# A change to a kernel

A Trainium2 kernel in raw Bass. Each change is traced through the code before it is run; then its result is given, and at the end why.

## The inputs

From the reference program:

~~~python
D_MODEL = 1024
BATCH = 1
SEQ = 256
DEPTH = 2
HEAD_DIM = 64
SB_HEADS = D_MODEL // 256
SB_WIDTH = SB_HEADS * HEAD_DIM
CV_WIDTH = D_MODEL // 4
CV_KERNEL = 31
DL_HEADS = D_MODEL // 128
DL_WIDTH = DL_HEADS * HEAD_DIM
MIX_WIDTH = SB_WIDTH + CV_WIDTH + DL_WIDTH
IN_WIDTH = 3 * SB_WIDTH + 2 * CV_WIDTH + 3 * DL_WIDTH
DL_PATTERN = ((128, 1), (512, 4), (2048, 16))
BLOCK = 128
ROPE_THETA = 10000.0
N_MEM = 256
X_HEADS = 4
X_HEAD_DIM = D_MODEL // X_HEADS
D_FF = 2816
FFN_KERNEL = 3
EPS = 1e-6
kernel_name = 'hybrid_stickbreak_conformer_dilated'
_drawn_inputs = setup_inputs
def setup_inputs(seed: int = 0) -> dict:
    key = jax.random.key(seed)
    ks = jax.random.split(key, 32)
    f32 = jnp.float32
    def dense(k, shape, fan_in):
        return jax.random.normal(k, shape, f32) * (fan_in ** -0.5)
    def gain(k, shape):
        return 1.0 + 0.02 * jax.random.normal(k, shape, f32)
    def bias(k, shape):
        return 0.02 * jax.random.normal(k, shape, f32)
    offset = jax.random.randint(ks[2], (BATCH, 1), 0, 1024, dtype=jnp.int32)
    positions = (offset + jnp.arange(SEQ, dtype=jnp.int32)[None, :]).astype(jnp.int32)
    return {
        'x': jax.random.normal(ks[0], (BATCH, SEQ, D_MODEL), f32),
        'mem': jax.random.normal(ks[1], (BATCH, N_MEM, D_MODEL), f32),
        'positions': positions,
        'mix_norm_pre': gain(ks[3], (DEPTH, D_MODEL)),
        'w_in': dense(ks[4], (DEPTH, D_MODEL, IN_WIDTH), D_MODEL),
        'cv_w': dense(ks[5], (DEPTH, CV_KERNEL, CV_WIDTH), CV_KERNEL),
        'cv_b': bias(ks[6], (DEPTH, CV_WIDTH)),
        'cv_ln_g': gain(ks[7], (DEPTH, CV_WIDTH)),
        'cv_ln_b': bias(ks[8], (DEPTH, CV_WIDTH)),
        'cv_pw_w': dense(ks[9], (DEPTH, CV_WIDTH, CV_WIDTH), CV_WIDTH),
        'cv_pw_b': bias(ks[10], (DEPTH, CV_WIDTH)),
        'w_out': dense(ks[11], (DEPTH, MIX_WIDTH, D_MODEL), MIX_WIDTH),
        'mix_norm_post': gain(ks[12], (DEPTH, D_MODEL)),
        'x_norm_pre': gain(ks[13], (DEPTH, D_MODEL)),
        'mem_norm': gain(ks[14], (DEPTH, D_MODEL)),
        'x_wq': dense(ks[15], (DEPTH, D_MODEL, D_MODEL), D_MODEL),
        'x_wk': dense(ks[16], (DEPTH, D_MODEL, D_MODEL), D_MODEL),
        'x_wv': dense(ks[17], (DEPTH, D_MODEL, D_MODEL), D_MODEL),
        'x_wo': dense(ks[18], (DEPTH, D_MODEL, D_MODEL), D_MODEL),
        'x_norm_post': gain(ks[19], (DEPTH, D_MODEL)),
        'ffn_norm_pre': gain(ks[20], (DEPTH, D_MODEL)),
        'ffn_w_up': dense(ks[21], (DEPTH, D_MODEL, 2 * D_FF), D_MODEL),
        'ffn_conv_w': dense(ks[22], (DEPTH, FFN_KERNEL, 2 * D_FF), FFN_KERNEL),
        'ffn_conv_b': bias(ks[23], (DEPTH, 2 * D_FF)),
        'ffn_w_down': dense(ks[24], (DEPTH, D_FF, D_MODEL), D_FF),
        'ffn_norm_post': gain(ks[25], (DEPTH, D_MODEL)),
    }
def setup_inputs(seed=0):
    import zlib
    import numpy as np
    out = dict(_drawn_inputs(seed))
    spreads = {}
    factors = {'cv_ln_g': 3.689,
     'cv_ln_b': 4.655,
     'mix_norm_post': 2.884,
     'x_norm_pre': 3.329,
     'x_norm_post': 3.29,
     'ffn_norm_pre': 2.988,
     'ffn_conv_b': 2.858,
     'ffn_norm_post': 4.114,
     'cv_pw_b': 2.975}
    for name, (base, spread) in spreads.items():
        noise = np.random.default_rng([zlib.crc32(name.encode()), seed]).standard_normal(out[name].shape)
        drawn = base * np.exp(spread * noise) if base else spread * noise
        out[name] = jnp.asarray(drawn.astype(out[name].dtype))
    for name, factor in factors.items():
        out[name] = (out[name] * factor).astype(out[name].dtype)
    return out
~~~

## The kernel

This version passes the check below. Parts that the changes do not touch are left out, as marked.

~~~python
from contextlib import ExitStack
import numpy as np
import concourse.bass as bass
from concourse import mybir
F32 = mybir.dt.float32
F32R = mybir.dt.float32r
BF16 = mybir.dt.bfloat16
I32 = mybir.dt.int32
ACT = mybir.ActivationFunctionType
ALU = mybir.AluOpType
AX_X = mybir.AxisListType.X
P = 128
DEPTH = 2
D = 1024
SEQ = 256
TOK = SEQ // P
KC = D // P
HD = 64
SB_W, CV_W, DL_W = 256, 256, 512
# ... lines 20 to 23 left out
X_HEADS = 4
EPS = 1e-6
NT = 512
HALF = HD // 2
UNITS = 2
GW = UNITS * NT
PER_TILE = KC // UNITS
# ... lines 31 to 33 left out
G_IN = G_WK0 + PER_TILE
G_DLQ, G_CV, G_DLK, G_DLV, G_SBQK, G_SBV = (G_IN + i * PER_TILE for i in range(6))
# ... lines 36 to 39 left out
G_XQ = G_WV1 + PER_TILE
G_XO = G_XQ + 2 * PER_TILE
G_UP = G_XO + 2 * PER_TILE
G_DOWN = G_UP + UP_TILES * PER_TILE
GROUPS = G_DOWN + 2 * DOWN_GROUPS
RING = 4
AHEAD = RING - 1
# ... lines 47 to 67 left out
AW = 3 * P
CC_ID = 0
CC_FRQ = CC_ID + P
CC_TRI = CC_FRQ + HALF
CC_ONE = CC_TRI + P
CC_SB = CC_ONE + P
CC_NEG = CC_SB + 2 * AW
CC_MUL = CC_NEG + AW
CC = CC_MUL + AW
MEM_G, MIX_PRE, MIX_POST, X_PRE, X_POST, FFN_PRE, FFN_POST = range(7)
class Chain:
    def __init__(self, engine, sem):
        self.engine, self.sem, self.n = engine, sem, 0
    def link(self, instruction):
        self.n += 1
        instruction.then_inc(self.sem, 1)
        self.engine.wait_ge(self.sem, self.n)
# ... lines 85 to 87 left out
    def __init__(self, sem, per_layer, before=0, unit=1):
        self.sem, self.per_layer, self.before, self.unit = sem, per_layer, before, unit
    def at(self, layer, n):
        return (layer * self.per_layer + (self.before + n)) * self.unit
def hybrid_trunk(nc, x, mem, pos, consts, gains, params, pw, stream, out):
    with ExitStack() as ctx:
        def sb(name, cols, dt=F32):
            return ctx.enter_context(nc.sbuf_tensor(name, [P, cols], dt))
        def signal(name, per_layer, before=0, unit=1):
            return Signal(ctx.enter_context(nc.semaphore(name)), per_layer, before, unit)
# ... lines 98 to 116 left out
        oT_hi = sb("oT_hi", KC * SEQ, F32R)
        oT_lo = sb("oT_lo", KC * SEQ, F32R)
# ... lines 119 to 127 left out
        V_hi = xT[:, 0:TOK * D]
# ... lines 129 to 132 left out
        cst = sb("cst", CC)
# ... lines 134 to 149 left out
        zs, sp, tt = (sb_a[:, i * 2 * AW:(i + 1) * 2 * AW] for i in range(3))
# ... lines 151 to 159 left out
        sbT = part(4 * SEQ).rearrange("p (c n) -> p c n", c=4)
# ... lines 161 to 185 left out
        acc2 = [ctx.enter_context(nc.psum_tensor(f"acc{s}", [P, TOK, NT], F32)) for s in range(2)]
        accs = [[a[:, t] for t in range(TOK)] for a in acc2]
        psA = ctx.enter_context(nc.psum_tensor("psAB", [P, 2, NT], F32))
        psAB = [psA[:, 0], psA[:, 1]]
        psC = ctx.enter_context(nc.psum_tensor("psCD", [P, 2, NT], F32))
        psCD = [psC[:, 0], psC[:, 1]]
# ... lines 192 to 197 left out
            return up_pair(j, n // 2)[:, n % 2]
# ... lines 199 to 204 stand in the diff
        gain_rows = arena[0:KC, 4 * D + NT + 3 * P:4 * D + NT + 4 * P]
# ... lines 206 to 211 stand in the diff
        tri = signs[:, 0:P]
        ones = signs[:, P:2 * P]
        sbmask = cst[:, CC_SB:CC_SB + 2 * AW]
        negm = cst[:, CC_NEG:CC_NEG + AW]
        mult = cst[:, CC_MUL:CC_MUL + AW]
# ... lines 217 to 219 left out
        w_used = signal("w_used", GROUPS, before=RING)
        mem0_in = signal("mem0_in", 0, before=1, unit=16)
        mem1_in = signal("mem1_in", 0, before=1, unit=16)
        head_in = signal("head_in", 0, before=1, unit=16)
# ... lines 224 to 231 left out
        gain0_cols = signal("gain0_cols", 0, before=1)
        diag_set = signal("diag_set", 0, before=TOK)
# ... lines 234 to 240 stand in the diff
        gpost_in = signal("gpost_in", 3, before=1, unit=16)
# ... lines 242 to 244 left out
        mem_sq = signal("mem_sq", 0, before=TOK)
# ... lines 246 to 254 left out
        h_sq = signal("h_sq", 3 * 2 * TOK)
# ... lines 256 to 258 left out
        xt_tr = signal("xt_tr", 3 * 2 * TOK)
        xt_hi = signal("xt_hi", 3 * 2 * TOK)
        xt_lo = signal("xt_lo", 3 * 2 * TOK)
# ... lines 262 to 286 left out
        sbT_in = signal("sbT_in", 2)
# ... lines 288 to 297 left out
        zs_ready = signal("zs_ready", 2)
# ... lines 299 to 326 left out
        xo_hi = signal("xo_hi", X_HEADS)
        xo_lo = signal("xo_lo", X_HEADS)
# ... lines 329 to 338 left out
        dve_chain = ctx.enter_context(nc.semaphore("dve_chain"))
        act_chain = ctx.enter_context(nc.semaphore("act_chain"))
        out_done = signal("out_done", 0, before=2 * TOK, unit=16)
        def st(i, n=1):
            return stat[:, i:i + n]
        S_HSQ, S_HMS, S_HRS, S_H0, S_YSQ, S_YMS, S_YRS, S_Y0, S_POW = 0, 4, 6, 8, 10, 14, 16, 18, 20
        S_MX, S_NB, S_DEN, S_RDEN = 24, 32, 40, 48
# ... lines 346 to 355 stand in the diff
            return v[:, 0:TOK * D].rearrange("p (m n) -> p m n", m=2)[:, :, hd * 2 * P:(hd + 1) * 2 * P]
# ... lines 357 to 389 left out
        def _(pool):
# ... lines 391 to 400 left out
            def before_sub_layer(l, i, t):
                pool.wait_ge(h_ms.sem, h_ms.at(l, TOK * i + t + 1))
                rsqrt(S_HRS + t, S_HMS + t).then_inc(h_rs.sem, 1)
            pool.dma_start(posi[:, :], pos).then_inc(pos_in.sem, 16)
            for l in range(DEPTH):
# ... lines 406 to 415 stand in the diff
            for l in range(DEPTH):
                def turn(i):
                    for t in range(TOK):
                        pool.wait_ge(y_ms.sem, y_ms.at(l, TOK * i + t + 1))
                        rsqrt(S_YRS + t, S_YMS + t).then_inc(y_rs.sem, 1)
                        if not ends(l, i):
                            before_sub_layer(l, i + 1, t)
                if l:
# ... lines 424 to 431 stand in the diff
                gain(gpre, gpre_in, l, X_PRE)
# ... lines 433 to 453 left out
        def _(act):
            own = Chain(act, act_chain)
            def memory_base(t):
                for b in range(2):
                    act.wait_ge(mt_tr.sem, 2 * t + b + 1)
                    act.activation(memn[:, t * D + b * NT:t * D + (b + 1) * NT], psCD[b], ACT.Copy).then_inc(mt_base.sem, 1)
            def memory_hi(l, t, n0=0):
                for b in range(2):
                    act.wait_ge(mt_scaled.sem, mt_scaled.at(l, n0 + 2 * t + b + 1))
                    act.activation(chunks(mT_hi, b, t), blocks(mem_scaled(t, b)), ACT.Copy).then_inc(mt_hi.sem, 1)
            def split_group(l, g):
                s = g % RING
                act.wait_ge(raw_in[s].sem, raw_in[s].at(l, g // RING + 1))
                act.wait_ge(w_used.sem, w_used.at(l, used_before(g)))
                act.activation(home(g)[0], raw[:, s * GW:(s + 1) * GW], ACT.Copy).then_inc(w_hi.sem, 1)
            def squares_h(l, i, t):
                for n in range(2):
                    cols = slice(t * D + n * NT, t * D + (n + 1) * NT)
# ... lines 472 to 507 stand in the diff
                    upto = min(upto, GROUPS * (DEPTH - l) - 1)
                    for g in range(split_to[0], upto + 1):
                        split_group(l, g)
                    split_to[0] = max(split_to[0], upto + 1)
# ... lines 512 to 514 left out
                def squares_first(bank_set, g_end):
                    act.wait_ge(w_used.sem, w_used.at(l, g_end))
# ... lines 517 to 558 left out
                def transposed_in(dst, src, g_end, arrived):
                    act.wait_ge(w_used.sem, w_used.at(l, g_end))
                    for b in range(2):
                        act.activation(dst[:, b * 2 * SEQ:(b + 1) * 2 * SEQ], src[b], ACT.Copy).then_inc(arrived.sem, 1)
# ... lines 563 to 601 left out
                def keep_hi(c):
                    act.wait_ge(sp_ready.sem, sp_ready.at(l, c + 1))
                    act.activation(sp_hi[:, :], sp, ACT.Copy).then_inc(sp_hi_in.sem, 1)
# ... lines 605 to 607 left out
                g_wk0, g_dlq, g_cv = first_groups(l)
                if l:
                    input_hi(0, 0)
                    split(6)
                    transposed_in(KT[:, 0:4 * SEQ], psAB, g_wk0 + PER_TILE, KT_in)
                    split(g_dlq + PER_TILE - 1)
                    input_hi(0, 1)
# ... lines 615 to 621 stand in the diff
                    memory_base(1)
                    split(g_cv + PER_TILE + 1)
                    memory_hi(0, 1, -2 * TOK)
                split(g_cv + PER_TILE - 1 + AHEAD)
# ... lines 626 to 628 left out
                act.wait_ge(w_used.sem, w_used.at(l, g_cv + PER_TILE))
                def columns(dst, ready, arrived):
                    for t in range(TOK):
                        act.wait_ge(ready.sem, ready.at(l, t + 1))
                        act.activation(dst[:, :, t * P:(t + 1) * P], blocks(psCD[t]), ACT.Copy).then_inc(arrived.sem, 1)
                if l:
                    act.activation(sig, accs[1][1][:, :], ACT.Sigmoid).then_inc(cv_sig.sem, 1)
# ... lines 636 to 657 left out
                for t in range(TOK):
                    if not l:
                        act.wait_ge(h_rs.sem, t + 1)
                    act.activation(dlv[:, t * NT:(t + 1) * NT], accs[1][t][:, :], ACT.Copy,
                                   scale=1.0 if l else st(S_HRS + t)).then_inc(dlv_in.sem, 1)
# ... lines 663 to 671 left out
                split(G_SBQK + 3 + AHEAD)
# ... lines 673 to 675 left out
                exp_pair(3)
# ... lines 677 to 684 stand in the diff
                split(G_SBV + 1 + AHEAD)
                keep_hi(0)
                act.wait_ge(w_used.sem, w_used.at(l, G_SBV + PER_TILE // 2))
                for t in range(TOK):
                    rows_t = slice(t * SB_W, (t + 1) * SB_W)
                    e = act.activation(sbv[:, rows_t], accs[1][0][:, rows_t], ACT.Copy, scale=1.0 if l else st(S_HRS + t))
# ... lines 691 to 735 left out
                def xp_columns(hd):
                    act.wait_ge(xp_tr.sem, xp_tr.at(l, hd + 1))
                    if hd:
                        act.wait_ge(xo_done.sem, xo_done.at(l, hd))
                    act.activation(xpT_hi[:, :], psCD[0][:, :], ACT.Copy).then_inc(xpT_in.sem, 1)
                def values_hi(hd):
                    act.wait_ge(V_in.sem, V_in.at(l, 2 * TOK))
                    act.wait_ge(w_used.sem, w_used.at(l, G_XQ + PER_TILE + 2))
# ... lines 744 to 750 stand in the diff
                    act.activation(mT_hi[:, cols], KT[:, cols], ACT.Copy).then_inc(k_hi.sem, 1)
# ... lines 752 to 754 left out
                for t in range(TOK):
                    act.wait_ge(rows_tr.sem, rows_tr.at(l, t + 1))
                    act.activation(by_chunk(qT_hi)[:, 0:4, t * P:(t + 1) * P], blocks(psCD[t]), ACT.Copy).then_inc(qT_in.sem, 1)
# ... lines 758 to 762 left out
                def queries_hi(b, done, n):
                    act.wait_ge(done.sem, done.at(l, n))
                    act.activation(qT_hi[:, (4 + 2 * b) * SEQ:(6 + 2 * b) * SEQ], accs[1][b][:, :],
                                   ACT.Copy).then_inc(qT_in.sem, 1)
                queries_hi(0, q_half, 1)
                xp_columns(0)
# ... lines 769 to 776 stand in the diff
                split(G_XO + AHEAD)
                split(G_XO + 2 + AHEAD)
                crossed_hi(2)
                xp_columns(3)
                split(G_XO + 4 + AHEAD)
# ... lines 782 to 843 left out
        def _(dve):
            own = Chain(dve, dve_chain)
            dve.memset(ones0, 1.0).then_inc(ones_set.sem, 1)
            tiny = lambda c: st(c, TOK)
            def split_group(l, g):
                s = g % RING
                cols = slice(s * GW, (s + 1) * GW)
                dve.wait_ge(w_hi.sem, w_hi.at(l, g + 1))
                hi, lo = home(g)
                dve.tensor_tensor(lo, raw[:, cols], hi.bitcast(F32), ALU.subtract).then_inc(w_lo.sem, 1)
# ... lines 854 to 883 left out
            def memory_scale(t):
                rows = slice(t * D, (t + 1) * D)
                dve.wait_ge(mem_rs.sem, mem_rs.at(0, t - TOK + 1))
                dve.tensor_scalar(xn[:, rows], memn[:, rows], st(S_MRS + t), None, ALU.mult).then_inc(mg_done.sem, 1)
            def memory_gain(l, t):
                for b in range(2):
                    dve.wait_ge(mt_base.sem, 2 * t + b + 1)
                    cols = mem_cols[:, l * KC + 4 * b:l * KC + 4 * b + 4].unsqueeze(2).to_broadcast([P, 4, P])
                    dve.tensor_tensor(blocks(mem_scaled(t, b)), blocks(memn[:, t * D + b * NT:t * D + (b + 1) * NT]), cols,
                                      ALU.mult).then_inc(mt_scaled.sem, 1)
# ... lines 894 to 898 left out
            def norm_input(l, i, t):
                dve.wait_ge(h_sq.sem, h_sq.at(l, 2 * TOK * i + 2 * t + 1))
                own.link(dve.tensor_scalar(st(S_H0 + t), st(S_HSQ + 2 * t), 1.0 / D, EPS, ALU.mult, ALU.add))
                dve.wait_ge(h_sq.sem, h_sq.at(l, 2 * TOK * i + 2 * (t + 1)))
                dve.scalar_tensor_tensor(st(S_HMS + t), st(S_HSQ + 2 * t + 1), 1.0 / D, st(S_H0 + t),
                                         ALU.mult, ALU.add).then_inc(h_ms.sem, 1)
            def norm_scale(l, i, t, n_gain):
                dve.wait_ge(gpre_in.sem, gpre_in.at(l, n_gain))
                dve.wait_ge(h_rs.sem, h_rs.at(l, TOK * i + t + 1))
                for n in range(2):
# ... lines 909 to 918 stand in the diff
            def roots_diagonal(t):
                dve.wait_ge(head_in.sem, 16)
                dve.wait_ge(h_rs.sem, t + 1)
                dve.tensor_scalar(diag[:, t * P:(t + 1) * P], ident, st(S_HRS + t), None,
                                  ALU.mult).then_inc(diag_set.sem, 1)
            def first_angles_scaled():
                dve.wait_ge(trig_ready.sem, 1)
                for t in range(TOK):
                    cols = slice(2 * t * HALF, 2 * (t + 1) * HALF)
                    own.link(dve.tensor_scalar(trig0[:, cols], trig[:, cols], st(S_HRS + t), None, ALU.mult))
# ... lines 929 to 944 stand in the diff
                    upto = min(upto, GROUPS * (DEPTH - l) - 1)
                    for g in range(split_to[0], upto + 1):
                        split_group(l, g)
                    split_to[0] = max(split_to[0], upto + 1)
                def input_lo(i, t):
                    for b in range(2):
                        dve.wait_ge(xt_hi.sem, xt_hi.at(l, 2 * TOK * i + 2 * t + b + 1))
                        dve.tensor_tensor(x_chunks(1, b, t), blocks(psCD[b]),
                                          x_chunks(0, b, t).bitcast(F32), ALU.subtract).then_inc(xt_lo.sem, 1)
# ... lines 954 to 1086 left out
                def conv_taps(lo, hi):
                    for j in range(lo, hi):
                        for c in range(2):
# ... lines 1090 to 1093 left out
                            else:
                                dve.wait_ge(own.sem, own.n - (0 if j == CV_K - 1 and c else 1))
                            e = dve.scalar_tensor_tensor(acc, src, w, acc, ALU.mult, ALU.add)
                            if j < CV_K - 1:
                                own.n += 1
                                e.then_inc(own.sem, 1)
                            else:
                                e.then_inc(conv_done.sem, 1)
# ... lines 1102 to 1109 stand in the diff
                def keep_lo(c):
                    dve.wait_ge(sp_hi_in.sem, sp_hi_in.at(l, c + 1))
                    dve.tensor_tensor(sp_lo[:, :], sp, sp_hi[:, :].bitcast(F32), ALU.subtract).then_inc(sp_lo_in.sem, 1)
                def sb_between(c):
# ... lines 1114 to 1116 left out
                    view = lambda a: a.rearrange("p (h n) -> p h n", h=2)
                    dve.tensor_tensor(view(tt), psA[:, :, 0:AW], view(zs), ALU.add).then_inc(t_ready.sem, 1)
                g_wk0, g_dlq, g_cv = first_groups(l)
# ... lines 1120 to 1127 left out
                else:
# ... lines 1129 to 1140 stand in the diff
                    split(g_cv + PER_TILE)
# ... lines 1142 to 1144 left out
                    dve.tensor_copy(root_row, psAB[1][:, 0:SEQ]).then_inc(root_row_in.sem, 1)
                    split(g_cv + PER_TILE + 1)
                    memory_lo(0, 1, -2 * TOK)
                    angles()
# ... lines 1149 to 1155 stand in the diff
                    dve.tensor_tensor(gated_rows, by_half(accs[1][0][:, :]), by_half(sig), ALU.mult).then_inc(gpad_in.sem, 1)
                else:
                    dve.wait_ge(root_row_in.sem, 1)
                    dve.wait_ge(w_used.sem, w_used.at(l, g_cv + PER_TILE))
                    dve.tensor_tensor(by_half(sig), by_half(accs[1][1][:, :]), by_token(2), ALU.mult).then_inc(gate_scaled.sem, 1)
                    own.link(dve.tensor_tensor(gated_rows, by_half(accs[1][0][:, :]), by_token(2), ALU.mult))
                    dve.wait_ge(cv_sig.sem, cv_sig.at(l, 1))
                    dve.tensor_tensor(gated_rows, gated_rows, by_half(sig), ALU.mult).then_inc(gpad_in.sem, 1)
# ... lines 1164 to 1201 left out
                split(G_SBQK + 2 + AHEAD)
# ... lines 1203 to 1205 left out
                scores_max(3)
# ... lines 1207 to 1212 stand in the diff
                split(G_SBV + AHEAD)
# ... lines 1214 to 1286 left out
                def values_lo(hd):
                    dve.wait_ge(v_hi.sem, v_hi.at(l, hd + 1))
                    dve.tensor_tensor(of_head(V_lo, hd), of_head(V, hd), of_head(V_hi, hd).bitcast(F32),
                                      ALU.subtract).then_inc(v_lo.sem, 1)
                def xp_lo(hd):
                    dve.wait_ge(xpT_in.sem, xpT_in.at(l, hd + 1))
                    dve.tensor_tensor(xpT_lo[:, :], psCD[0][:, :], xpT_hi[:, :].bitcast(F32),
                                      ALU.subtract).then_inc(xp_lo_in.sem, 1)
# ... lines 1295 to 1301 stand in the diff
                    queries_lo_rows(t)
# ... lines 1303 to 1310 left out
                xp_lo(0)
# ... lines 1312 to 1320 stand in the diff
                values_lo(2)
# ... lines 1322 to 1330 stand in the diff
                turn_to_up()
# ... lines 1332 to 1394 left out
        def _(pe):
            pe.nop().then_inc(w_used.sem, RING)
            pe.wait_ge(idle_set.sem, 1)
            def flip(dst, src, n=4):
                for i in range(n):
                    e = pe.transpose(dst[:, i * P:(i + 1) * P], src[:, i * P:(i + 1) * P], ident)
                return e
# ... lines 1402 to 1405 left out
            def first_memory(t):
                pe.wait_ge(mg_done.sem, mg_done.at(0, t - TOK + 1))
                for b in range(2):
                    if t:
                        pe.wait_ge(mt_base.sem, b + 1)
                    else:
                        pe.wait_ge(xt_lo.sem, 2 * TOK - 1 + b)
                    flip(psCD[b], xn[:, t * D + b * NT:t * D + (b + 1) * NT]).then_inc(mt_tr.sem, 1)
# ... lines 1414 to 1421 stand in the diff
                              start=True, stop=True)
            def spread_roots():
                pe.wait_ge(ones_set.sem, 1)
                for t in range(TOK):
# ... lines 1426 to 1438 stand in the diff
                    per = GW // width
                    for g in range(g0, g0 + groups):
# ... lines 1441 to 1452 left out
                        e.then_inc(w_used.sem, 1)
                def transposed_product(g0, groups, rhs, outs, k0=0, k_of=KC):
                    hi, lo, step = rhs
                    for g in range(g0, g0 + groups):
                        s = g % RING
                        pe.wait_ge(w_lo.sem, w_lo.at(l, g + 1))
                        for u in range(UNITS):
                            k = k0 + (g - g0) * UNITS + u
                            toks = slice(k * step, k * step + SEQ)
                            for c in range(4):
                                cols = slice(s * GW + u * NT + c * P, s * GW + u * NT + (c + 1) * P)
                                dst = feature_chunk(outs, c)[:, 0:SEQ]
# ... lines 1465 to 1580 left out
                def dl_values(c):
                    pe.wait_ge(pT_in.sem, pT_in.at(l, 2 * c + 2))
                    for r in range(2):
                        o, v0 = accs[1][1][r * HD:(r + 1) * HD, :], (2 * c + r) * HD
# ... lines 1585 to 1604 left out
                def sb_values(c, bank):
                    pe.wait_ge(a_ready.sem, a_ready.at(l, c + 1))
                    for r in range(2):
                        o, v0 = bank[r * HD:(r + 1) * HD, :], (2 * c + r) * HD
# ... lines 1609 to 1613 left out
                g_wk0, g_dlq, g_cv = first_groups(l)
# ... lines 1615 to 1621 left out
                else:
                    def first_pass(which, g, t):
                        hi_w, hi_x = which
# ... lines 1625 to 1630 stand in the diff
                            e = pe.matmul(acc[0][t], xT[:, 2 * k * SEQ + a0:2 * k * SEQ + a0 + P],
                                          w[:, g * GW + u * NT:g * GW + (u + 1) * NT],
                                          start=k == 0 and hi_w and hi_x, stop=k == KC - 1 and (not hi_x if t else not hi_w))
                        return e
                    both_hi, low_x, low_w = (True, True), (True, False), (False, True)
# ... lines 1636 to 1659 stand in the diff
                else:
                    transposed_product(g_cv, 1, X, acc[1])
                    memory_gains()
                    first_memory(0)
                    transposed_product(g_cv + 1, 1, X, acc[1], k0=2)
# ... lines 1665 to 1697 left out
                def stick_values(t):
                    for g in range(G_SBV, G_SBV + PER_TILE // 2):
                        if not t:
                            pe.wait_ge(w_lo.sem, w_lo.at(l, g + 1))
                        for u in range(2 * UNITS):
                            k = (g - G_SBV) * 2 * UNITS + u
                            cols = slice(g % RING * GW + u * SB_W, g % RING * GW + (u + 1) * SB_W)
                            dst = accs[1][0][:, t * SB_W:(t + 1) * SB_W]
# ... lines 1706 to 1769 left out
                def x_scores(hd):
                    if hd >= 2:
                        pe.wait_ge(xe_done.sem, xe_done.at(l, hd - 1))
                    for t in range(TOK):
                        for i in range(2):
                            dst, at = psAB[hd % 2][:, t * SEQ:(t + 1) * SEQ], (2 * hd + i) * SEQ
# ... lines 1776 to 1780 left out
                def x_flip(hd):
                    pe.wait_ge(xp_ready.sem, xp_ready.at(l, hd + 1))
                    for m in range(2):
                        for t in range(TOK):
                            e = pe.transpose(psCD[0][:, m * SEQ + t * P:m * SEQ + (t + 1) * P],
                                             xp[:, hd % 2, t, m * P:(m + 1) * P], ident)
# ... lines 1787 to 1797 stand in the diff
                            pe.matmul(dst, V_lo[:, v0:v0 + P], p_hi, start=False, stop=False)
                    pe.wait_ge(xp_lo_in.sem, xp_lo_in.at(l, hd + 1))
# ... lines 1800 to 1806 stand in the diff
                    pe.wait_ge(w_lo.sem, w_lo.at(l, g + 1))
                    for u in units:
                        k = KC - UNITS + u
                        x_hi, x_lo = (xT[:, (2 * k + part) * SEQ:(2 * k + part + 1) * SEQ] for part in range(2))
                        for c in range(2 * b, 2 * b + 2):
                            cols = slice(g % RING * GW + u * NT + c * P, g % RING * GW + u * NT + (c + 1) * P)
                            dst = feature_chunk(acc[1], c)[:, 0:SEQ]
# ... lines 1814 to 1828 left out
                last_queries(G_XQ + PER_TILE + 3, 1, range(1, UNITS)).then_inc(w_used.sem, 1)
# ... lines 1830 to 1836 left out
                def wo(hd, n, t):
                    at = wo_groups.index((hd, n))
                    if not t:
                        pe.wait_ge(w_lo.sem, w_lo.at(l, G_XO + at + 1))
                    e = one_tile(G_XO + at, O, acc[n][t], 2 * hd, t, hd == 0, hd == X_HEADS - 1)
                    if t:
# ... lines 1843 to 1860 stand in the diff
                wo(3, 0, 0)
# ... lines 1862 to 1867 left out
                def up(i, t):
# ... lines 1869 to 1872 left out
                    if k0 % 4 == 0:
                        pe.wait_ge(xt_lo.sem, xt_lo.at(l, 4 * TOK + 2 * t + k0 // 4 + 1))
# ... lines 1875 to 1955 left out
    before = np.concatenate([np.arange(SEQ)[None, :] > i, j > i], axis=1)
# ... lines 1957 to 1984 left out
~~~

## The check

Each version is built for the chip and then run in the instruction-level simulator with its race detector on. The run must end, and the outputs must be finite and agree with the reference within bounds. A version can fail by a data race, a semaphore race, a deadlock, NaN or inf, wrong values, a read of memory that it has not written, or a refusal by the build. The simulator fills memory that was never written with NaN and refuses most reads of bytes that still belong to an earlier tile.

## Change 1, to the kernel above

~~~diff
--- before.py
+++ after.py
@@ -199,6 +199,7 @@
         def up_pair(j, n):
             return ((psC, acc2[1]) if j % 2 == 0 else (psA, acc2[0]))[n]
         attended = accs[1][1][:, 0:SEQ]
+        crossed_bank = [psCD[1], accs[0][1][:, :]]
         y_banks = [[a[:, :] for a in accs[0]], [a[:, :] for a in accs[1]], psAB]
         ones0 = arena[:, 4 * D + NT:4 * D + NT + P]
         diag = arena[:, 4 * D + NT + P:4 * D + NT + 3 * P]
@@ -206,6 +207,9 @@
         root_row = gpre[:, 0:SEQ]
         trig0 = gpre[:, SEQ:SEQ + TOK * 2 * HALF]
         gain0 = gpre[:, SEQ + TOK * 2 * HALF:SEQ + TOK * 2 * HALF + KC]
+        first_bank = lambda t, b: (psAB if t else psCD)[b]
+        first_block = lambda t, b, c: psAB[1][:, (c - 2) * P:(c - 1) * P] if not t and not b and c >= 2 else \
+            first_bank(t, b)[:, c * P:(c + 1) * P]
         by_token = lambda n: root_row.unsqueeze(1).to_broadcast([P, n, SEQ])
         mem_gains = gpost[0:DEPTH * KC, 0:P]
         ident = cst[:, CC_ID:CC_ID + P]
@@ -234,7 +238,8 @@
         root_spread = signal("root_spread", 0, before=1)
         root_row_in = signal("root_row_in", 0, before=1)
         gate_scaled = signal("gate_scaled", 0, before=1)
-        sbT_raw = signal("sbT_raw", 0, before=2)
+        x0_hi_rest = signal("x0_hi_rest", 0, before=1)
+        x0_tr = signal("x0_tr", 0, before=1)
         gpre_in = signal("gpre_in", 3, unit=16)
         mem_gains_in = signal("mem_gains_in", 0, before=1, unit=16)
         mem_gains_tr = signal("mem_gains_tr", 0, before=1)
@@ -346,10 +351,13 @@
         S_BN, S_MV, S_LMS, S_LRS = 56, 68, 72, 74
         S_XMX, S_XNB, S_XDEN, S_XRD = 76, 80, 84, 88
         S_MMS, S_MRS = 92, 94
+        S_KRS = S_MMS
         def x_chunks(part, b, t):
             return xT_part(part)[:, 4 * b:4 * b + 4, t * P:(t + 1) * P]
         def chunks(buf, b, t):
             return buf[:, :].rearrange("p (c n) -> p c n", c=KC)[:, 4 * b:4 * b + 4, t * P:(t + 1) * P]
+        def by_half(a):
+            return a.rearrange("p (c n) -> p c n", c=2)
         def blocks(ps, n=4):
             return ps[:, 0:n * P].rearrange("p (c n) -> p c n", c=n)
         def of_head(v, hd):
@@ -406,10 +414,10 @@
                 pool.dma_start(mem_gains[l * KC:(l + 1) * KC, :],
                                gains[l, MEM_G, :].rearrange("(k n) -> k n", k=KC)).then_inc(mem_gains_in.sem, 16)
             for t in range(TOK):
-                before_sub_layer(0, 0, t)
-            for t in range(TOK):
                 pool.wait_ge(mem_ms.sem, mem_ms.at(0, t - TOK + 1))
                 rsqrt(S_MRS + t, S_MMS + t).then_inc(mem_rs.sem, 1)
+            for t in range(TOK):
+                before_sub_layer(0, 0, t)
             load_params(0)
             pool.wait_ge(mem_gains_tr.sem, 1)
             gain(gpost, gpost_in, 0, MIX_POST)
@@ -424,8 +432,6 @@
                     pool.wait_ge(xn_ready.sem, xn_ready.at(l, 2 * TOK))
                 else:
                     pool.wait_ge(root_row_in.sem, 1)
-                    pool.wait_ge(sbT_raw.sem, 2)
-                    pool.tensor_tensor(sbT, sbT, by_token(4), ALU.mult).then_inc(sbT_in.sem, 2)
                     pool.wait_ge(gpad_in.sem, 1)
                     pool.wait_ge(k_roped.sem, TOK)
                     pool.wait_ge(sbT_in.sem, 2)
@@ -472,36 +478,36 @@
                     act.wait_ge(h_ready.sem, h_ready.at(l, 2 * TOK * (i - 1) + 2 * t + n + 1))
                     act.activation(junk[:, cols], h[:, cols], ACT.Square, accum_out=st(S_HSQ + 2 * t + n)).then_inc(h_sq.sem, 1)
             def squares_x(t):
+                act.wait_ge(mem_sq.sem, mem_sq.at(0, t + 1 - TOK))
                 for n in range(2):
                     act.wait_ge((x1_in if t else x0_in[n]).sem, 16)
                     cols = slice(t * D + n * NT, t * D + (n + 1) * NT)
                     act.activation(junk[:, cols], h[:, cols], ACT.Square, accum_out=st(S_HSQ + 2 * t + n)).then_inc(h_sq.sem, 1)
             def squares_memory(t, landed):
-                act.wait_ge(h_sq.sem, h_sq.at(0, 2 * TOK))
                 act.wait_ge(landed.sem, 16)
                 act.activation(junk[:, t * D:(t + 1) * D], memn[:, t * D:(t + 1) * D], ACT.Square,
                                accum_out=st(S_YSQ + t)).then_inc(mem_sq.sem, 1)
-            def first_input_hi(t, b):
+            def first_input_hi(t, b, n=4):
                 act.wait_ge(gain0_cols.sem, 1)
-                act.wait_ge(xt_tr.sem, 2 * t + b + 1)
-                for c in range(4):
-                    e = act.activation(x_chunks(0, b, t)[:, c], blocks(psCD[b])[:, c], ACT.Copy,
+                act.wait_ge(x0_tr.sem, 1)
+                if t or b:
+                    act.wait_ge(xt_tr.sem, 2 * t + b + 1)
+                for c in range(n):
+                    e = act.activation(x_chunks(0, b, t)[:, c], first_block(t, b, c), ACT.Copy,
                                        scale=gain0[:, 4 * b + c:4 * b + c + 1])
                 e.then_inc(xt_hi.sem, 1)
+            act.dma_start(cst[:, 0:CC_TRI], consts[:, 0:CC_TRI]).then_inc(head_in.sem, 16)
             act.dma_start(gain_rows, gains[0, MIX_PRE, :].rearrange("(k p) -> k p", p=P)).then_inc(gain0_in.sem, 16)
-            act.dma_start(cst[:, 0:CC_TRI], consts[:, 0:CC_TRI]).then_inc(head_in.sem, 16)
             act.wait_ge(half_set.sem, 1)
             own.link(act.activation(junk[:, 0:1], st(S_POW), ACT.Sin))
-            first_input_hi(0, 0)
+            first_input_hi(0, 0, 2)
             split_group(0, 0)
+            split_group(0, 1)
             first_input_hi(0, 1)
-            split_group(0, 1)
-            for b in range(2):
-                first_input_hi(1, b)
+            first_input_hi(1, 0)
             split_group(0, 2)
             split_group(0, 3)
-            squares_x(0)
-            squares_x(1)
+            first_input_hi(1, 1)
             for l in range(DEPTH):
                 split_to = [RING]
                 def split(upto):
@@ -615,7 +621,10 @@
                 else:
                     for t, landed in enumerate((mem0_in, mem1_in)):
                         squares_memory(t, landed)
-                    split(g_cv + PER_TILE - 1)
+                        split(g_cv + t)
+                    for t in range(TOK):
+                        squares_x(t)
+                        split(g_cv + 2 + t)
                     memory_base(0)
                     split(g_cv + PER_TILE)
                     memory_hi(0, 0, -2 * TOK)
@@ -677,8 +686,11 @@
                 split(G_SBV + AHEAD)
                 mixed_hi(5, o_done, 2, attended)
                 p_columns(2)
-                transposed_in(sbT.rearrange("p c n -> p (c n)"), [a[:, :] for a in accs[0]], G_SBQK + PER_TILE,
-                              sbT_in if l else sbT_raw)
+                if l:
+                    transposed_in(sbT.rearrange("p c n -> p (c n)"), [a[:, :] for a in accs[0]], G_SBQK + PER_TILE, sbT_in)
+                else:
+                    act.wait_ge(w_used.sem, w_used.at(l, G_SBQK + PER_TILE))
+                    act.activation(sbT[:, 2:4], by_half(accs[0][1][:, :]), ACT.Copy).then_inc(sbT_in.sem, 1)
                 scale_pair(3)
                 mixed_hi(6, o_done, 3, attended)
                 softplus_pair(0)
@@ -744,7 +756,8 @@
                     act.activation(of_head(V_hi, hd), of_head(V, hd), ACT.Copy).then_inc(v_hi.sem, 1)
                 def crossed_hi(hd):
                     act.wait_ge(xo_done.sem, xo_done.at(l, hd + 1))
-                    act.activation(oT_hi[:, hd * 2 * SEQ:(hd + 1) * 2 * SEQ], psCD[1][:, :], ACT.Copy).then_inc(xo_hi.sem, 1)
+                    act.activation(oT_hi[:, hd * 2 * SEQ:(hd + 1) * 2 * SEQ], crossed_bank[hd % 2],
+                                   ACT.Copy).then_inc(xo_hi.sem, 1)
                 for b in range(2):
                     split(G_XQ + PER_TILE + 2 * b)
                     cols = slice(b * 4 * SEQ, (b + 1) * 4 * SEQ)
@@ -769,8 +782,8 @@
                 queries_hi(1, w_used, G_XQ + 2 * PER_TILE)
                 split(G_XQ + 2 * PER_TILE - 1 + AHEAD)
                 exp_head(2)
+                xp_columns(1)
                 crossed_hi(0)
-                xp_columns(1)
                 exp_head(3)
                 crossed_hi(1)
                 xp_columns(2)
@@ -909,10 +922,17 @@
                     cols = slice(t * D + n * NT, t * D + (n + 1) * NT)
                     dve.scalar_tensor_tensor(xn[:, cols], h[:, cols], st(S_HRS + t),
                                              gpre[:, n * NT:(n + 1) * NT], ALU.mult, ALU.mult).then_inc(xn_ready.sem, 1)
+            def first_input_rest():
+                dve.wait_ge(xt_tr.sem, 1)
+                for c in range(2, 4):
+                    e = dve.tensor_scalar(x_chunks(0, 0, 0)[:, c], first_block(0, 0, c), gain0[:, c:c + 1], None,
+                                          ALU.mult)
+                e.then_inc(x0_hi_rest.sem, 1)
+                dve.wait_ge(x0_hi_rest.sem, 1)
             def first_input_lo(t, b):
                 dve.wait_ge(xt_hi.sem, 2 * t + b + 1)
                 for c in range(4):
-                    e = dve.scalar_tensor_tensor(x_chunks(1, b, t)[:, c], blocks(psCD[b])[:, c],
+                    e = dve.scalar_tensor_tensor(x_chunks(1, b, t)[:, c], first_block(t, b, c),
                                                  gain0[:, 4 * b + c:4 * b + c + 1],
                                                  x_chunks(0, b, t)[:, c].bitcast(F32), ALU.mult, ALU.subtract)
                 e.then_inc(xt_lo.sem, 1)
@@ -929,16 +949,15 @@
             dve.wait_ge(gain0_tr.sem, 1)
             dve.tensor_copy(gain0, psAB[0][:, 0:KC]).then_inc(gain0_cols.sem, 1)
             dve.wait_ge(gain0_cols.sem, 1)
+            first_input_rest()
             first_input_lo(0, 0)
             split_group(0, 0)
+            split_group(0, 1)
             first_input_lo(0, 1)
-            split_group(0, 1)
-            for b in range(2):
-                first_input_lo(1, b)
+            first_input_lo(1, 0)
             split_group(0, 2)
             split_group(0, 3)
-            for t in range(TOK):
-                norm_input(0, 0, t)
+            first_input_lo(1, 1)
             for l in range(DEPTH):
                 split_to = [RING]
                 def split(upto):
@@ -1102,8 +1121,13 @@
                 def sb_masked(c):
                     dve.wait_ge(z_done.sem, z_done.at(l, c + 1))
                     view = lambda a: a.rearrange("p (h n) -> p h n", h=2)
-                    dve.scalar_tensor_tensor(view(zs), psA[:, :, 0:AW], HD ** -0.5, view(sbmask),
-                                             ALU.mult, ALU.add).then_inc(zs_ready.sem, 1)
+                    if l:
+                        e = dve.scalar_tensor_tensor(view(zs), psA[:, :, 0:AW], HD ** -0.5, view(sbmask), ALU.mult, ALU.add)
+                    else:
+                        for t, (a, b) in enumerate(((0, SEQ), (SEQ, AW))):
+                            e = dve.scalar_tensor_tensor(view(zs)[:, :, a:b], psA[:, :, a:b], st(S_KRS + t),
+                                                         view(sbmask)[:, :, a:b], ALU.mult, ALU.add)
+                    e.then_inc(zs_ready.sem, 1)
                 def sb_keep(c):
                     dve.wait_ge(sp0_ready.sem, sp0_ready.at(l, c + 1))
                     dve.scalar_tensor_tensor(sp, zs, 0.0, sp, ALU.max, ALU.add).then_inc(sp_ready.sem, 1)
@@ -1129,12 +1153,14 @@
                     for t in range(TOK):
                         dve.wait_ge(mem_sq.sem, mem_sq.at(0, t + 1 - TOK))
                         mean_square(S_MMS + t, S_YSQ + t).then_inc(mem_ms.sem, 1)
-                    memory_scale(0)
-                    split(g_cv)
-                    memory_scale(1)
+                        split(g_cv + t)
+                        memory_scale(t)
+                    for t in range(TOK):
+                        norm_input(0, 0, t)
+                        split(g_cv + 2 + t)
                     for t in range(TOK):
                         roots_diagonal(t)
-                    split(g_cv + PER_TILE - 1)
+                    own.link(dve.tensor_scalar(st(S_KRS, TOK), st(S_HRS, TOK), HD ** -0.5, None, ALU.mult))
                     dve.wait_ge(mem_gains_tr.sem, 1)
                     own.link(dve.tensor_copy(mem_cols[:, :], psAB[0][:, 0:DEPTH * KC]))
                     memory_gain(0, 0)
@@ -1149,7 +1175,6 @@
                     dve.memset(gpad[:, :, 0:CV_K - 1], 0.0).then_inc(gpad_zero.sem, 1)
                     dve.wait_ge(par_in.sem, par_in.at(l, 0))
                 split(g_cv + PER_TILE - 1 + AHEAD)
-                by_half = lambda a: a.rearrange("p (c n) -> p c n", c=2)
                 gated_rows = gpad[:, :, CV_K - 1:CV_K - 1 + SEQ]
                 if l:
                     dve.wait_ge(cv_sig.sem, cv_sig.at(l, 1))
@@ -1207,6 +1232,9 @@
                 split(G_SBQK + 3 + AHEAD)
                 conv_taps(16, 17)
                 mixed_lo(2, 5, attended)
+                if not l:
+                    dve.wait_ge(w_used.sem, w_used.at(l, G_SBQK + PER_TILE))
+                    dve.tensor_tensor(sbT[:, 0:2], by_half(accs[0][0][:, :]), by_token(2), ALU.mult).then_inc(sbT_in.sem, 1)
                 probabilities(3)
                 conv_taps(17, 19)
                 sb_masked(0)
@@ -1295,7 +1323,7 @@
                 def crossed_lo(hd):
                     dve.wait_ge(xo_hi.sem, xo_hi.at(l, hd + 1))
                     cols = slice(hd * 2 * SEQ, (hd + 1) * 2 * SEQ)
-                    dve.tensor_tensor(oT_lo[:, cols], psCD[1][:, :], oT_hi[:, cols].bitcast(F32),
+                    dve.tensor_tensor(oT_lo[:, cols], crossed_bank[hd % 2], oT_hi[:, cols].bitcast(F32),
                                       ALU.subtract).then_inc(xo_lo.sem, 1)
                 split(G_XQ + PER_TILE + 1 + AHEAD)
                 for t in range(TOK):
@@ -1312,9 +1340,9 @@
                 cross_max(2)
                 queries_lo(1)
                 cross_norm(2)
-                crossed_lo(0)
                 xp_lo(1)
                 cross_max(3)
+                crossed_lo(0)
                 split(G_XQ + 2 * PER_TILE - 1 + AHEAD)
                 cross_norm(3)
                 crossed_lo(1)
@@ -1322,9 +1350,10 @@
                 xp_lo(2)
                 split(G_XO + AHEAD)
                 values_lo(3)
-                split(G_XO + 2 + AHEAD)
+                split(G_XO + 1 + AHEAD)
                 crossed_lo(2)
                 xp_lo(3)
+                split(G_XO + 2 + AHEAD)
                 split(G_XO + 4 + AHEAD)
                 crossed_lo(3)
                 dve.wait_ge(gpost_in.sem, gpost_in.at(l, 1))
@@ -1414,8 +1443,12 @@
             def first_input(t, b):
                 pe.wait_ge((x1_in if t else x0_in[b]).sem, 16)
                 if t:
-                    pe.wait_ge(xt_lo.sem, b + 1)
-                flip(psCD[b], h[:, t * D + b * NT:t * D + (b + 1) * NT]).then_inc(xt_tr.sem, 1)
+                    pe.wait_ge(gain0_cols.sem, 1)
+                if t or b:
+                    flip(first_bank(t, b), h[:, t * D + b * NT:t * D + (b + 1) * NT]).then_inc(xt_tr.sem, 1)
+                else:
+                    flip(psCD[0], h, 2).then_inc(x0_tr.sem, 1)
+                    flip(psAB[1], h[:, 2 * P:], 2).then_inc(xt_tr.sem, 1)
             def idle_products(n):
                 for i in range(n):
                     pe.matmul(accs[1][0][:, :], idle[:, :], idle[:, :].unsqueeze(1).to_broadcast([P, NT // P, P]),
@@ -1426,13 +1459,12 @@
                     pe.wait_ge(diag_set.sem, t + 1)
                     e = pe.matmul(psAB[1][:, t * P:(t + 1) * P], ones0, diag[:, t * P:(t + 1) * P], start=True, stop=True)
                 e.then_inc(root_spread.sem, 1)
-            idle_products(7)
+            idle_products(6)
             pe.wait_ge(head_in.sem, 16)
             pe.wait_ge(gain0_in.sem, 16)
             pe.matmul(psAB[0][:, 0:KC], gain_rows, ident[0:KC, 0:KC], start=True, stop=True).then_inc(gain0_tr.sem, 1)
             first_input(0, 0)
-            idle_products(5)
-            first_input(0, 1)
+            idle_products(4)
             for l in range(DEPTH):
                 def product(g0, groups, lhs, outs, k0=0, k_of=KC, width=NT, order=None):
                     hi, lo, step = lhs
@@ -1625,6 +1657,8 @@
                         if not t:
                             pe.wait_ge((w_hi if hi_w else w_lo).sem, g + 1)
                         pe.wait_ge((xt_hi if hi_x else xt_lo).sem, 2 * t + g // 2 + 1)
+                        if g == 1 and not t:
+                            pe.wait_ge(x0_hi_rest.sem, 1)
                         w, a0 = (whi if hi_w else wlo), (0 if hi_x else SEQ) + t * P
                         for u in range(UNITS):
                             k = g * UNITS + u
@@ -1636,24 +1670,30 @@
                     first_pass(both_hi, 0, 0)
                     first_pass(low_x, 0, 0)
                     first_pass(low_w, 0, 0)
+                    first_input(0, 1)
                     first_pass(both_hi, 1, 0)
                     first_pass(low_x, 1, 0)
+                    first_input(1, 0)
+                    first_input(1, 1)
                     first_pass(low_w, 1, 0)
-                    for b in range(2):
-                        first_input(1, b)
+                    first_pass(both_hi, 0, 1)
+                    first_pass(both_hi, 1, 1)
+                    first_pass(low_w, 0, 1)
+                    first_pass(low_w, 1, 1)
+                    first_pass(low_x, 0, 1).then_inc(w_used.sem, 1)
+                    first_pass(low_x, 1, 1).then_inc(w_used.sem, 1)
                     first_pass(both_hi, 2, 0)
                     first_pass(low_x, 2, 0)
-                    first_pass(both_hi, 0, 1)
-                    first_pass(both_hi, 1, 1)
-                    first_pass(low_w, 2, 0)
                     first_pass(both_hi, 3, 0)
                     first_pass(low_x, 3, 0)
+                    first_pass(low_w, 2, 0)
+                    first_pass(low_w, 3, 0)
                     first_pass(both_hi, 2, 1)
-                    first_pass(low_w, 3, 0)
                     first_pass(both_hi, 3, 1)
-                    for g in range(PER_TILE):
-                        first_pass(low_w, g, 1)
-                        first_pass(low_x, g, 1).then_inc(w_used.sem, 1)
+                    first_pass(low_w, 2, 1)
+                    first_pass(low_w, 3, 1)
+                    first_pass(low_x, 2, 1).then_inc(w_used.sem, 1)
+                    first_pass(low_x, 3, 1).then_inc(w_used.sem, 1)
                 if l:
                     transposed_product(g_cv, PER_TILE, X, acc[1])
                     rows_to_columns(qr, q_roped, 0, q_tr)
@@ -1787,11 +1827,11 @@
                     e.then_inc(xp_tr.sem, 1)
                 def x_values(hd):
                     pe.wait_ge(xpT_in.sem, xpT_in.at(l, hd + 1))
-                    if hd:
-                        pe.wait_ge(xo_lo.sem, xo_lo.at(l, hd))
+                    if hd >= 2:
+                        pe.wait_ge(xo_lo.sem, xo_lo.at(l, hd - 1))
                     pe.wait_ge(v_lo.sem, v_lo.at(l, hd + 1))
                     for i in range(2):
-                        dst = psCD[1][:, i * SEQ:(i + 1) * SEQ]
+                        dst = crossed_bank[hd % 2][:, i * SEQ:(i + 1) * SEQ]
                         for m in range(2):
                             v0, p_hi = m * D + (2 * hd + i) * P, xpT_hi[:, m * SEQ:(m + 1) * SEQ]
                             pe.matmul(dst, V_hi[:, v0:v0 + P], p_hi, start=i == 0 and m == 0, stop=False)
@@ -1800,7 +1840,7 @@
                     for i in range(2):
                         for m in range(2):
                             v0 = m * D + (2 * hd + i) * P
-                            e = pe.matmul(psCD[1][:, i * SEQ:(i + 1) * SEQ], V_hi[:, v0:v0 + P],
+                            e = pe.matmul(crossed_bank[hd % 2][:, i * SEQ:(i + 1) * SEQ], V_hi[:, v0:v0 + P],
                                           xpT_lo[:, m * SEQ:(m + 1) * SEQ], start=False, stop=i == 1 and m == 1)
                     e.then_inc(xo_done.sem, 1)
                 def last_queries(g, b, units):
@@ -1843,18 +1883,18 @@
                         e.then_inc(w_used.sem, 1)
                     elif hd == X_HEADS - 1:
                         e.then_inc(y_tile0.sem, 1)
+                x_values(1)
+                x_flip(2)
                 pe.wait_ge(xo_lo.sem, xo_lo.at(l, 1))
                 wo(0, 0, 0)
-                x_values(1)
-                x_flip(2)
                 wo(0, 1, 0)
+                x_values(2)
+                x_flip(3)
                 pe.wait_ge(xo_lo.sem, xo_lo.at(l, 2))
                 wo(1, 0, 0)
-                x_values(2)
-                x_flip(3)
                 wo(1, 1, 0)
+                x_values(3)
                 pe.wait_ge(xo_lo.sem, xo_lo.at(l, 3))
-                x_values(3)
                 wo(2, 0, 0)
                 wo(2, 1, 0)
                 pe.wait_ge(xo_lo.sem, xo_lo.at(l, X_HEADS))
~~~

### Trace

1. The diff, hunk by hunk.
- New names: `crossed_bank` (psCD[1], accs[0][1]), `first_bank`, `first_block` (blocks 2-3 of tile (0,0) in psAB[1]), `x0_hi_rest`, `x0_tr`, `S_KRS = S_MMS` (stat 92, 93), a global `by_half`; `sbT_raw` removed.
- Pool: memory rsqrt before `before_sub_layer`; the sbT scaling and its wait removed.
- ACT: `squares_x` waits on `mem_sq`; `squares_memory` loses its `h_sq` wait; `first_input_hi` takes `n` and `x0_tr`; DMAs swapped; prologue reordered; squares moved into layer 0; layer 0 copies only `sbT[:, 2:4]`; `crossed_hi` bank and order.
- DVE: `first_input_rest`; prologue reordered; `sb_masked` per key tile; `norm_input` moved; write of `st(S_KRS, TOK)`; `sbT[:, 0:2]` scaling; `crossed_lo` bank and order.
- PE: `first_input` banks; fewer idle products; `x0_hi_rest` wait; first passes reordered; `x_values` bank and wait; `wo` order.

2. Prologue, psAB[0]. The gain matmul writes columns 0:8, DVE copies them and raises `gain0_cols`. The next writer, `first_input(1, 0)`, waits `gain0_cols` 1. Ordered.

3. Prologue, tile (0,0). PE writes psCD[0] (`x0_tr` 1), then psAB[1] (`xt_tr` 1). ACT reads psCD[0] blocks 0-1 after `x0_tr`; DVE reads psAB[1] after `xt_tr` 1: different banks. `first_input_lo(0, 0)` reads psCD[0] after `xt_hi` 1, when ACT is done, and reads hi chunks 2-3 after its own `x0_hi_rest` wait. `first_pass` with g=0 uses k=0,1, written by ACT; g=1 uses k=2,3 and waits `x0_hi_rest`. Chunk 2 is `psAB[1][:, 0:P]` from `h[:, 2 * P:]`, so indices agree.

4. Can `first_input(1, 1)` overwrite psAB[1] under DVE's reads? Earlier on PE, `first_pass(low_x, 0, 0)` waited `xt_lo` 1, raised by the last of those reads. Closed. Counts follow the formula: `xt_tr` 2, 3, 4 for (0,1), (1,0), (1,1); `xt_hi` and `xt_lo` arrive in the same order. ACT `first_input_hi(1, 1)` follows splits 2 and 3, which wait only for ring credits from the `nop`. PE's order needs `xt_lo` 3 at `low_x, 0, 1`, `xt_lo` 2 at g=2, t=0, and 4 at `low_x, 2, 1`; each is producible. Start is on (both_hi, 0, t), k=0; stop on `low_w, 3, 0` and `low_x, 3, 1`, still last per tile. `w_used` for group 0 follows all six of its passes; the Trainium skill, "TensorE: Matmul & The Clock Gate", states matmuls start and end in program order.

5. Later writers of psAB. `memory_gains()` follows `low_x, 3, 1`, which waited `xt_lo` 4; `spread_roots` waits `diag_set`, raised by DVE after the lo reads. `first_memory(0)` waits `xt_lo` 3 and 4. Closed.

6. Squares. `squares_x(t)` overwrites `junk` after `mem_sq` t+1, which replaces the dropped wait. `squares_memory(0)` writes `junk[:, 0]` after the Sin, which `own.link` completed. No cycle: ACT `split(g_cv + t)` needs `w_used` of first-pass groups, which need only prologue work; DVE `memory_scale(t)` needs `mem_rs`, which Pool now issues first; `h_rs` follows `h_ms`, which follows `squares_x`. `memory_scale` writes `xn` no earlier relative to its readers than PE's `mg_done` wait demands.

7. Is `S_KRS` written under a reader of `S_MMS`? Pool's `rsqrt(S_MRS + t, S_MMS + t)` raises `mem_rs`; DVE waited for both values in `memory_scale`. `h_rs` 2 was waited in `roots_diagonal(1)`. Its read in `sb_masked` comes after `own.link`. Whether layer 1 uses 92-93 again lies in omitted lines.

8. sbT in layer 0. `sbT_in` takes one increment from DVE and one from ACT; Pool's printed wait is for 2, which needs both. PE's waits on `sbT_in` are left out. DVE reads accs[0][0], ACT accs[0][1]: separate banks, both after `w_used` at `G_SBQK + PER_TILE`. DVE has split only to `G_SBQK + 6` before, enough for PE to reach it. `root_row` in `gpre` is kept by Pool's `sbT_in` 2 wait before `gain(gpre, ...)`. Values: queries scaled by column, keys by partition with `S_KRS + t`; `before` is built from a SEQ-wide block and a P-wide block, matching (0, 256) and (256, 384) with key tiles 0 and 1. The two halves write disjoint columns of `zs`; the increment sits on the second, and the Trainium skill, "PSUM — Partial Sum Buffer", gives the Vector queue as strict FIFO.

9. `crossed_bank`, reuse between heads. `x_values(2)` writes psCD[1] after `xo_lo` 1; `x_values(3)` writes accs[0][1] after `xo_lo` 2; each `xo_lo` follows `xo_hi`. `start=i == 0 and m == 0` clears the bank's bits. Closed.

10. Does `wo` touch accs[0][1] meanwhile? `wo(hd, n, t)` writes `acc[n][t]`; printed calls up to `wo(3, 0, 0)` have t=0, so acc[0][0] and acc[1][0]. Whether `acc` equals `accs` is omitted, but t=0 never names index 1. t=1 calls come after `xo_lo` 4. `wo(0, 1, 0)` writes acc[1][0], read by `queries_hi(0)`/`queries_lo(0)`, which precede `crossed_lo(0)` on DVE; `xo_lo` 1 is waited first.

11. Earlier readers of accs[0][1] before `x_values(1)`. The first query tile is copied out as rows (`rows_tr`, `queries_lo_rows`); those lines are omitted. PE's own transposes of those rows and the scores come before `x_values(1)`, and `x_values(1)` waits `xpT_in` 2 and `v_lo` 2, both later on ACT and DVE than the query work. No printed reader remains.

12. xpT buffers. `xp_columns(1)` waits `xo_done` 1 before overwriting `xpT_hi`; DVE `xp_lo(0)`, which reads it, raised `xp_lo_in` 1 before `xo_done` 1. `x_flip(2)` writes psCD[0] after `x_values(1)` waited `xp_lo_in` 2. Ordered.

13. Deadlock in the new cross order? `x_values(1)` needs `xp_columns(1)`, `xp_lo(1)`, `v_lo` 2. `x_flip(2)` needs `cross_norm(2)`, before `xp_lo(1)`. DVE `cross_max(3)` before `crossed_lo(0)` needs `x_scores(3)`, placed in omitted PE lines ahead of `x_values(1)`, the printed sequence holding no later call. `x_values(2)` needs `xp_lo(2)` and `values_lo(2)`, after `crossed_lo(1)` and `split(G_XO + 2)`, which needs only query groups used. `x_values(3)` needs `xp_lo(3)`, after `split(G_XO + 4)`. On ACT, `xp_columns(3)` follows `split(G_XO + 2 + AHEAD)`, group G_XO+5. With four ring slots this would need group G_XO+1 released, yet releases come only at t=1, after `xo_lo` 4. The passing code already had this ACT order with `x_values(3)` before any t=1 call, so the constant is resolved by `home(g)` and `used_before(g)`: the wo groups all stay resident. Those functions are omitted; the diff adds no such dependence.

14. Weighing. No printed line leads to a failure. The riskiest new accesses are PE's write of accs[0][1] in `x_values(1)`, closed by the `xpT_in` and `v_lo` waits and later by `xo_lo.at(l, hd - 1)`, and the two-engine `sbT_in`, whose printed wait needs both increments. A wait for 1 on it in omitted lines would be a semaphore race. The forecast is a pass.

Verdict before the run: it passes the check (chance of passing: 62 in 100).

### Result

The version passed the check. It also gave the right result on a Trainium2 chip.

## Why change 1 passed

A near version failed with a data race:

~~~text
PsumBankConflict: PSUM bank conflict (core 0): Activation READ(psCD) and the earlier DVE READ(psCD) both use PSUM bank 6, partitions 0-31, and nothing orders them: the earlier instruction is DVE instruction #4 and engine Activation is only synchronized with DVE instructions through #2.
[cut]
~~~

From that version to this one:

~~~diff
--- before.py
+++ after.py
@@ -209,4 +209,6 @@
         gain0 = gpre[:, SEQ + TOK * 2 * HALF:SEQ + TOK * 2 * HALF + KC]
         first_bank = lambda t, b: (psAB if t else psCD)[b]
+        first_block = lambda t, b, c: psAB[1][:, (c - 2) * P:(c - 1) * P] if not t and not b and c >= 2 else \
+            first_bank(t, b)[:, c * P:(c + 1) * P]
         by_token = lambda n: root_row.unsqueeze(1).to_broadcast([P, n, SEQ])
         mem_gains = gpost[0:DEPTH * KC, 0:P]
@@ -238,4 +240,5 @@
         gate_scaled = signal("gate_scaled", 0, before=1)
         x0_hi_rest = signal("x0_hi_rest", 0, before=1)
+        x0_tr = signal("x0_tr", 0, before=1)
         gpre_in = signal("gpre_in", 3, unit=16)
         mem_gains_in = signal("mem_gains_in", 0, before=1, unit=16)
@@ -487,7 +490,9 @@
             def first_input_hi(t, b, n=4):
                 act.wait_ge(gain0_cols.sem, 1)
-                act.wait_ge(xt_tr.sem, 2 * t + b + 1)
+                act.wait_ge(x0_tr.sem, 1)
+                if t or b:
+                    act.wait_ge(xt_tr.sem, 2 * t + b + 1)
                 for c in range(n):
-                    e = act.activation(x_chunks(0, b, t)[:, c], blocks(first_bank(t, b))[:, c], ACT.Copy,
+                    e = act.activation(x_chunks(0, b, t)[:, c], first_block(t, b, c), ACT.Copy,
                                        scale=gain0[:, 4 * b + c:4 * b + c + 1])
                 e.then_inc(xt_hi.sem, 1)
@@ -921,5 +926,5 @@
                 dve.wait_ge(xt_tr.sem, 1)
                 for c in range(2, 4):
-                    e = dve.tensor_scalar(x_chunks(0, 0, 0)[:, c], blocks(psCD[0])[:, c], gain0[:, c:c + 1], None,
+                    e = dve.tensor_scalar(x_chunks(0, 0, 0)[:, c], first_block(0, 0, c), gain0[:, c:c + 1], None,
                                           ALU.mult)
                 e.then_inc(x0_hi_rest.sem, 1)
@@ -928,5 +933,5 @@
                 dve.wait_ge(xt_hi.sem, 2 * t + b + 1)
                 for c in range(4):
-                    e = dve.scalar_tensor_tensor(x_chunks(1, b, t)[:, c], blocks(first_bank(t, b))[:, c],
+                    e = dve.scalar_tensor_tensor(x_chunks(1, b, t)[:, c], first_block(t, b, c),
                                                  gain0[:, 4 * b + c:4 * b + c + 1],
                                                  x_chunks(0, b, t)[:, c].bitcast(F32), ALU.mult, ALU.subtract)
@@ -1440,5 +1445,9 @@
                 if t:
                     pe.wait_ge(gain0_cols.sem, 1)
-                flip(first_bank(t, b), h[:, t * D + b * NT:t * D + (b + 1) * NT]).then_inc(xt_tr.sem, 1)
+                if t or b:
+                    flip(first_bank(t, b), h[:, t * D + b * NT:t * D + (b + 1) * NT]).then_inc(xt_tr.sem, 1)
+                else:
+                    flip(psCD[0], h, 2).then_inc(x0_tr.sem, 1)
+                    flip(psAB[1], h[:, 2 * P:], 2).then_inc(xt_tr.sem, 1)
             def idle_products(n):
                 for i in range(n):
~~~

The change splits the high half of input tile (0,0) between two engines. ACT runs `first_input_hi(0, 0, 2)` on chunks 0 and 1 while DVE runs `first_input_rest()` on chunks 2 and 3, and no wait orders the two reads against each other.

The deciding rule is in the Trainium skill, "PSUM — Partial Sum Buffer": two engines may not access one bank and quadrant at once, reads against reads and disjoint columns included. The message applies the same rule.

`first_block` keeps the reads apart: chunks `c >= 2` of that tile come from `psAB[1]`, filled by `flip(psAB[1], h[:, 2 * P:], 2)`. ACT then has psCD[0] to itself, after `x0_tr`. DVE reaches psCD[0] only in `first_input_lo(0, 0)`, after `xt_hi` 1.

In the near version DVE read `blocks(psCD[0])[:, c]` and ACT read `blocks(first_bank(t, b))[:, c]`, both released by `xt_tr` 1. The message names an Activation read and a DVE read of psCD in bank 6. It gives DVE #4 with ACT synchronized through #2, likely the second `tensor_scalar` and the `gain0` copy behind `gain0_cols`. That version on a chip: not run.

In the original kernel only `first_input_lo` read these blocks on DVE, after `xt_hi`.

The trace in hindsight. Step 3 decided it: it placed ACT on psCD[0] and DVE on psAB[1], "different banks", the exact conflict of the near version. Step 4 closed the reuse of psAB[1] through `xt_lo` 1. Step 14 ranked `crossed_bank` and `sbT_in` as riskiest and left this pair out.

One clause of step 4 is false: ACT's splits 2 and 3 do not wait only for ring credits, since `split_group` first waits on `raw_in[s]` and takes its `w_used` count from `used_before(g)`, which is left out.

Steps 7, 8, 10, 11 and 13 rested on left-out lines: stat 92 and 93 in layer 1, PE's `sbT_in` waits, `acc`, the earlier readers of accs[0][1], and `used_before`. Step 13 partly argued from the passing code. The pass settles these doubts for the checker: no deadlock, data race or semaphore race. The chip run gave right values.

To carry over. When the evacuation of one PSUM tile is split between ScalarE and VectorE, check that the two reads fall in different banks or quadrants, or that a wait orders them; disjoint columns of one bank and quadrant are not enough.
